# A change to a kernel

A Trainium2 kernel in Tile. Each change is traced through the code before it is run; then its result is given, and at the end why.

## The inputs

From the reference program:

~~~python
D_MODEL = 1024
BATCH = 1
SEQ = 2048
DEPTH = 2
GRID_W = 64
CTX_LEN = 256
N_MIXERS = 3
NORM_EPS = 1e-6
A_WIDTH = 2 * D_MODEL
A_CHUNK = 128
A_GROUPS = 8
B_WIDTH = 2 * D_MODEL
B_WINDOWS = (2, 4, 8, 16)
B_GROUP_W = B_WIDTH // len(B_WINDOWS)
C_HEAD_DIM = 64
C_Q_HEADS = D_MODEL // C_HEAD_DIM
C_KV_HEADS = C_Q_HEADS // 4
C_GROUP = C_Q_HEADS // C_KV_HEADS
C_QW = C_Q_HEADS * C_HEAD_DIM
C_KVW = C_KV_HEADS * C_HEAD_DIM
C_WINDOW = 128
C_BLOCK = 128
ROPE_THETA = 10000.0
kernel_name = 'hybrid_gmlp_pool_swa_prefix_dit'
_first_inputs = setup_inputs
_narrow_inputs = setup_inputs
~~~

The reference program's inputs, by name, type and shape:

~~~text
x: float32 [1, 2048, 1024]
c: float32 [1, 1024]
ctx: float32 [1, 256, 1024]
c_ctx: float32 [1024]
ada_w: float32 [2, 1024, 3072]
ada_b: float32 [2, 3072]
norm_g: float32 [2, 1024]
final_g: float32 [1024]
gmlp_w_in: float32 [1, 1024, 6144]
gmlp_vnorm_g: float32 [1, 2048]
gmlp_vnorm_b: float32 [1, 2048]
gmlp_w_s: float32 [1, 8, 128, 128]
gmlp_b_s: float32 [1, 8, 128]
gmlp_w_out: float32 [1, 2048, 1024]
pool_w_in: float32 [1, 1024, 4096]
pool_w_grp: float32 [1, 4, 512, 512]
pool_scale: float32 [1, 2048]
pool_w_out: float32 [1, 2048, 1024]
attn_w_in: float32 [0, 1024, 2560]
attn_sink: float32 [0, 16]
attn_w_out: float32 [0, 1024, 1024]
~~~

## The kernel

This version passes the check below.

~~~python
from collections import deque
from contextlib import ExitStack
from functools import partial
import numpy as np
import concourse.bass as bass
import concourse.tile as tile
from concourse import mybir
from concourse.masks import make_identity
from concourse._compat import with_exitstack
F32 = mybir.dt.float32
F32R = mybir.dt.float32r
AF = mybir.ActivationFunctionType
ALU = mybir.AluOpType
P = 128
D = 1024
L = 2048
KD = D // P
NC = 16
TB = 512
W2 = 2 * TB
WIN = (2, 4, 8, 16)
EPS = 1e-6
SMALL = (("c", KD), ("ada_b0", 24), ("ada_b1", 24), ("norm_g0", KD), ("norm_g1", KD),
         ("vn_g", NC), ("vn_b", NC), ("pool_scale", NC), ("final_g", KD))
NPAIR = 9
LAST = ((W2 - 8, 388), (W2 + 380, 388), (W2 + 768, 256))
class Stream:
    LEAD = 4
    def __init__(self):
        self.jobs, self.ready, self.loaded, self.made, self.ahead, self.end = [], {}, 0, 0, 3, 10 ** 6
    def add(self, *jobs):
        self.jobs.extend(jobs)
        return list(range(len(self.jobs) - len(jobs), len(self.jobs)))
    def make(self, n=1):
        for _ in range(n):
            n = min(len(self.jobs), self.end)
            while self.loaded < min(n, self.made + 1 + self.LEAD):
                load = self.jobs[self.loaded][0]
                if load is not None:
                    load()
                self.loaded += 1
            if self.made < n:
                self.ready[self.made] = self.jobs[self.made][1]()
                self.made += 1
    def get(self, i):
        self.make(max(0, i + self.ahead + 1 - self.made))
        return self.ready[i]
@with_exitstack
def hybrid_kernel(ctx: ExitStack, tc: tile.TileContext, a: dict):
    nc = tc.nc
    cst = ctx.enter_context(tc.tile_pool(name="cst", bufs=1))
    big = ctx.enter_context(tc.tile_pool(name="big", bufs=1))
    pair_pool = ctx.enter_context(tc.tile_pool(name="pair", bufs=NPAIR))
    sp = ctx.enter_context(tc.tile_pool(name="sp", bufs=2))
    ps = ctx.enter_context(tc.tile_pool(name="ps", bufs=8, space=bass.MemoryType.PSUM))
    dram = ctx.enter_context(tc.tile_pool(name="dram", bufs=1, space=bass.MemoryType.DRAM))
    wf_d = dram.tile([8, 2, P, 2, 4, P], F32, name="wf_d")
    t_d = dram.tile([8, 2, P, W2], F32, name="t_d")
    x1_d = dram.tile([KD, P, L], F32, name="x1_d")
    x2_d = dram.tile([KD, P, W2], F32, name="x2_d")
    v_d = dram.tile([2, 8, P, 8, 2 * P], F32, name="v_d")
    y_d = dram.tile([2, 8, 7, P, TB], F32, name="y_d")
    to_d = dram.tile([8, 2, P, W2], F32, name="to_d")
    y1_d = dram.tile([8, 7, P, TB - 4], F32, name="y1_d")
    y2_d = dram.tile([NC, P, W2 + 8], F32, name="y2_d")
    tp_d = dram.tile([8, 2, P, W2], F32, name="tp_d")
    bt_d = dram.tile([8, P, 2 * P], F32, name="bt_d")
    BIG = {"A": 6, "V": 4, "Q": 2, "X": 2}
    def bigtile(tag, dtype=F32R, name="big"):
        return big.tile([P, W2 * 2], dtype, name=name, tag=tag, bufs=BIG[tag])
    wk = None
    WK = {}
    def work(tag, width=512):
        return wk.tile([P, WK[tag][0]], F32, name=tag, tag=tag, bufs=WK[tag][1])[:, 0:width]
    def bank(name="ps"):
        return ps.tile([P, 512], F32, name=name, tag="ps")
    def part(pair, *idx):
        return tuple(t[idx] for t in pair)
    every = slice(None)
    def mm3(out, w, x, first, last, onto=False):
        nc.tensor.matmul(out, w[0], x[0], start=first and not onto, stop=False, skip_group_check=onto)
        nc.tensor.matmul(out, w[0], x[1], start=False, stop=False, skip_group_check=onto)
        nc.tensor.matmul(out, w[1], x[0], start=False, stop=last, skip_group_check=onto)
    def put(pair, src):
        nc.scalar.copy(pair[0], src)
        nc.vector.tensor_sub(pair[1], src, pair[0].bitcast(F32))
    side = deque()
    def do_side(n=1000):
        for _ in range(min(n, len(side))):
            side.popleft()()
    st = Stream()
    def st_load(dst, src):
        st.last = nc.sync.dma_start(dst, src).ins
    def load(dst, src):
        with tc.issue_after(st.last):
            nc.sync.dma_start(dst, src)
    def new_pair():
        return (pair_pool.tile([P, 512], F32R, name="whi", tag="whi"),
                pair_pool.tile([P, 512], F32R, name="wlo", tag="wlo"))
    RAW = {}
    def raw_tile():
        return RAW["pool"].tile([P, W2], F32, name="raw", tag="raw")
    def split(src):
        p = part(new_pair(), every, slice(0, src.shape[1]))
        put(p, src)
        return p
    def half_jobs(src, step=W2):
        box = []
        def load():
            box.append(raw_tile())
            for o in range(0, W2, step):
                st_load(box[0][:, o:o + step], src()[:, o:o + step])
        return (load, lambda: split(box[0][:, 0:512])), (None, lambda: split(box[0][:, 512:W2]))
    def halves(src, step=W2):
        return st.add(*half_jobs(src, step))
    ORDER = (1, 2, 4, 6, 7, 5, 3)
    def unit_jobs(q):
        m = {}
        def load():
            r1, r2 = r = [raw_tile(), raw_tile()]
            for kh in range(2):
                st_load(r[kh], q(kh))
            m["b"] = r1[:, 0:512], r1[:, 512:W2], r2[:, 0:512], r2[:, 512:W2]
        def j1():
            return split(m["b"][0])
        def j2():
            return split(m["b"][2])
        def j4():
            b11, b12, b21, b22 = m["b"]
            nc.vector.tensor_sub(b11, b12, b11)
            m["t2"] = work("t2")
            nc.vector.tensor_sub(m["t2"], b22, b11)
            nc.vector.tensor_sub(b21, b21, m["t2"])
            return split(b21)
        def j7():
            b11, b12, b21, b22 = m["b"]
            nc.vector.tensor_sub(b12, b22, b12)
            return split(b12)
        return [(load, j1), (None, j2), (None, j4), (None, lambda: split(m["t2"])), (None, j7),
                (None, lambda: split(m["b"][0])), (None, lambda: split(m["b"][3]))]
    def unit_jobs_made(c, q):
        src = ((q, 0, 0), (q, 1, 0), (t_d, 1, 0), (t_d, 1, 1), (t_d, 0, 1), (t_d, 0, 0), (q, 1, 1))
        jobs, box = [], []
        for i, (t, kh, nh) in enumerate(src):
            o = (i % 2) * 512
            def load(i=i, o=o, t=t, kh=kh, nh=nh):
                if i % 2 == 0:
                    box.append(raw_tile())
                src = t_d[c, kh] if t is t_d else q(kh)
                st_load(box[-1][:, o:o + 512], src[:, nh * 512:nh * 512 + 512])
            jobs.append((load, lambda i=i, o=o: split(box[i // 2][:, o:o + 512])))
        return jobs
    def two_units(u, g, mixed):
        n = 3 if mixed else len(ORDER)
        i = st.add(*u[:n], *g[:n], *u[n:], *g[n:])
        m = len(ORDER) + n
        return dict(zip(ORDER, i[:n] + i[2 * n:m])), dict(zip(ORDER, i[n:2 * n] + i[m:]))
    def wf(c, kh):
        return wf_d[c, kh].rearrange("p h k n -> p (h k n)")
    half = []
    def half_job(src):
        box = []
        def load():
            if not half:
                t = raw_tile()
                half.extend((t[:, 512:W2], t[:, 0:512]))
            box.append(half.pop())
            st_load(box[0], src())
        return st.add((load, lambda: split(box[0])))[0]
    def fusion_jobs(g):
        rhs, lhs = [], [[], []]
        for kh in range(2):
            for cc in range(4):
                if kh == 0 and cc % 2 == 0:
                    rhs += halves(lambda cc=cc: a["pool_grp"][g, cc // 2], 512 if g == 0 and cc == 0 else W2)
                lhs[kh].append(half_job(lambda kh=kh, cc=cc: a["pool_wpT"][g, cc, :, kh * 512:kh * 512 + 512]))
        return rhs, lhs
    VORDER = (1, 2, 6, 7, 5, 3, 4)
    def v_jobs():
        out = []
        for n in range(2):
            row, low, last = [None] * 4, [None] * 4, [None] * 4
            both = []
            def first(k, n=n, row=row):
                def load():
                    r = raw_tile()
                    st_load(r, a["g_wv"][n, k])
                    row[k] = r[:, 0:512], r[:, 512:W2]
                return load, lambda: split(row[k][0])
            def second(k, n=n, low=low, both=both):
                def load():
                    if k % 2 == 0:
                        both.append(raw_tile())
                    low[k] = both[-1][:, (k % 2) * 512:(k % 2) * 512 + 512]
                    st_load(low[k], a["g_wv"][n, k + 4, :, 0:512])
                return load, lambda: split(low[k])
            def sixth(k, n=n, row=row, low=low, last=last):
                def load():
                    last[k] = work("s")
                    st_load(last[k], a["g_wv"][n, k + 4, :, 512:W2])
                def make():
                    b11, b12 = row[k]
                    nc.vector.tensor_sub(b11, b12, b11)
                    t2 = work("t2")
                    nc.vector.tensor_sub(t2, last[k], b11)
                    nc.vector.tensor_sub(low[k], low[k], t2)
                    return split(t2)
                return load, make
            def seventh(k, row=row, last=last):
                def make():
                    b12 = row[k][1]
                    nc.vector.tensor_sub(b12, last[k], b12)
                    return split(b12)
                return None, make
            made = {1: first, 2: second, 6: sixth, 7: seventh,
                    5: lambda k, row=row: (None, lambda: split(row[k][0])),
                    3: lambda k, last=last: (None, lambda: split(last[k])),
                    4: lambda k, low=low: (None, lambda: split(low[k]))}
            out.append({pn: st.add(*[made[pn](k) for k in range(4)]) for pn in VORDER})
        return out
    def ug_jobs():
        return [two_units(unit_jobs(lambda kh, c=c: a["g_wu"][c, kh]), unit_jobs(lambda kh, c=c: a["g_wg"][c, kh]), False)
                for c in range(8)]
    CORDER = (1, 2, 6, 5, 7, 3, 4)
    def co_jobs(y, w, t, n):
        src = {1: lambda k: w(k, 0)[:, 0:512], 2: lambda k: w(k, 1)[:, 0:512], 3: lambda k: w(k, 1)[:, 512:W2],
               5: lambda k: t[k, 0][:, 0:512], 7: lambda k: t[k, 0][:, 512:W2],
               4: lambda k: t[k, 1][:, 0:512], 6: lambda k: t[k, 1][:, 512:W2]}
        def two(k, pn):
            box = []
            def load():
                box.append(raw_tile())
                st_load(box[0][:, 0:n], y(k, pn))
                st_load(box[0][:, 512:W2], src[pn](k))
            return (load, lambda: split(box[0][:, 0:n])), (None, lambda: split(box[0][:, 512:W2]))
        return {pn: [st.add(*two(k, pn)) for k in range(8)] for pn in CORDER}
    def c0_jobs(pb):
        return co_jobs(lambda k, pn: y_d[pb, k, pn - 1], lambda k, h: a["g_wo"][2 * k + h], to_d, TB)
    def y1_job(c, t0, n, pair):
        box = []
        def load():
            box.append(work("g", n))
            st_load(box[0], y2_d[c, :, t0 - W2 + 8:t0 - W2 + 8 + n])
        def make():
            p = pair()
            put(p, box[0])
            return p
        return load, make
    def c1_jobs():
        return co_jobs(lambda k, pn: y1_d[k, pn - 1], lambda k, h: a["p_wo"][k + 8 * h], tp_d, TB - 4)
    def c2_jobs(t0, n):
        held = []
        def y(c):
            def pair():
                if c % 4 == 0:
                    tag = ("V", "V", "Q", "X")[c // 4]
                    held.append((bigtile(tag), bigtile(tag)))
                return part(held[c // 4], every, slice((c % 4) * 512, (c % 4) * 512 + n))
            return st.add(y1_job(c, t0, n, pair))
        def w(c, h):
            return [half_job(lambda: a["p_wo"][c][:, h * 512:h * 512 + 512])]
        ys, ws = [], [[], []]
        for c in range(NC):
            ys += y(c)
            ws[0] += w(c, 0)
        for c in range(NC):
            ws[1] += w(c, 1)
        return ys, ws
    jf = [fusion_jobs(g) for g in range(4)]
    jv, jug, jc0 = [], [], []
    for b in (0, 2):
        jv.append(v_jobs())
        jug.append(ug_jobs())
        jc0.append(c0_jobs(b // 2))
    def pg_jobs():
        return [two_units(unit_jobs_made(c, partial(wf, c)),
                          unit_jobs(lambda kh, c=c: a["p_wg"][c, kh]), False) for c in range(8)]
    FIRST = ((0, TB - 4), (TB - 4, TB - 4))
    jpg = [pg_jobs()]
    jc1 = c1_jobs()
    jpg.append(pg_jobs())
    jc2 = [c2_jobs(*s) for s in LAST]
    l0_stack = ExitStack()
    RAW["pool"] = l0_stack.enter_context(tc.tile_pool(name="raw0", bufs=6))
    wk = l0_stack.enter_context(tc.tile_pool(name="wk0", bufs=1))
    WK.update(g=(512, 9), s=(512, 4), th=(512, 1), t2=(512, 2), ra=(512, 1), x=(512, 2), bw=(3 * P, 1))
    st.ahead, st.LEAD = 4, 6
    st.end = jpg[0][0][1][ORDER[0]]
    st.get(0)
    smalls = cst.tile([P, sum(w for _, w in SMALL)], F32, name="smalls")
    nc.gpsimd.dma_start(smalls, a["smalls"])
    small, o = {}, 0
    for name, w in SMALL:
        small[name] = smalls[:, o:o + w]
        o += w
    c_sb, vg, vb, psc, fg = (small[n] for n in ("c", "vn_g", "vn_b", "pool_scale", "final_g"))
    ada_b = [small[f"ada_b{i}"] for i in range(2)]
    norm_g = [small[f"norm_g{i}"] for i in range(2)]
    ident = cst.tile([P, P], F32, name="ident")
    make_identity(nc, ident)
    ones = cst.tile([P, P], F32, name="ones")
    nc.gpsimd.memset(ones, 1.0)
    nhalf = cst.tile([P, 8], F32, name="nhalf")
    nc.gpsimd.memset(nhalf, -0.5)
    warm = bank("warm")
    for i in range(10):
        nc.tensor.matmul(warm[:, 0:P], ones, ones, start=True, stop=True)
    th8 = cst.tile([P, KD], F32, name="th8")
    nc.scalar.activation(th8, c_sb, AF.Tanh, scale=0.5)
    cond = cst.tile([P, KD], F32, name="cond")
    nc.vector.scalar_tensor_tensor(cond, th8, 1.0, c_sb, ALU.add, ALU.mult)
    nc.vector.tensor_scalar_mul(cond, cond, 0.5)
    mod = [cst.tile([P, 24], F32, name=f"mod{i}") for i in range(2)]
    acol = [cst.tile([P, KD], F32, name=f"acol{i}") for i in range(2)]
    def ahead(n, fetch, places=2):
        got = []
        def get(i):
            while len(got) < min(n, i + 1 + places):
                got.append(fetch(len(got)))
            return got[i]
        return get
    def ada_steps(i, g0, ng, raw, acc_tile):
        box = []
        cols = slice(g0 * P, (g0 + ng) * P)
        def fetch(k):
            r = raw()[:, 0:ng * P]
            load(r, a["ada_w"][i, k, :, cols])
            return r
        row = ahead(KD, fetch, 1)
        def step(k):
            if k == 0:
                box.append(acc_tile())
            acc = box[0][:, 0:ng * P]
            r = row(k)
            if k == 0:
                nc.vector.tensor_scalar_mul(acc, r, cond[:, 0:1])
            else:
                nc.vector.scalar_tensor_tensor(acc, r, cond[:, k:k + 1], acc, ALU.mult, ALU.add)
        def last():
            acc = box[0]
            pm = bank("pm")
            for m in range(ng):
                nc.tensor.matmul(pm[:, m:m + 1], acc[:, m * P:(m + 1) * P], ones[:, 0:1], start=True, stop=True)
            s = slice(g0, g0 + ng)
            nc.vector.tensor_add(mod[i][:, s], pm[:, 0:ng], ada_b[i][:, s])
            if g0 < 16 <= g0 + ng:
                nc.vector.scalar_tensor_tensor(acol[i], mod[i][:, KD:2 * KD], 1.0, norm_g[i], ALU.add, ALU.mult)
        return [partial(row, 0)] + [partial(step, k) for k in range(KD)] + [last]
    def ada_late(i, *gs):
        return [f for g in gs for t in (ada_steps(i, g, 4, lambda: work("x"), lambda: work("ra")),)
                for f in t[:-1] + [rest] * 4 + t[-1:]]
    def rsqrt(out, v, tmp):
        pw, cols = v.shape
        power = nc.gpsimd.tensor_tensor(out, v, nhalf[:pw, 0:cols], ALU.pow).ins
        nc.vector.tensor_mul(tmp, out, out)
        nc.vector.tensor_mul(tmp, tmp, v)
        nc.vector.tensor_scalar(tmp, tmp, -0.5, 1.5, ALU.mult, ALU.add)
        nc.vector.tensor_mul(out, out, tmp)
        return power
    class Rms:
        def __init__(self, n, acc, sq):
            self.n, self.acc_tag, self.sq_tag = n, acc, sq
        def square(self, x, first):
            n = self.n
            if first:
                self.acc = work(self.acc_tag, n)
                nc.scalar.activation(self.acc, x, AF.Square)
            else:
                sq = work(self.sq_tag, n)
                nc.scalar.activation(sq, x, AF.Square)
                nc.vector.tensor_add(self.acc, self.acc, sq)
        def root(self):
            n = self.n
            nt = (n + P - 1) // P
            pc = bank("pss")
            for t in range(nt):
                w = min(P, n - t * P)
                nc.tensor.matmul(pc[:w, t:t + 1], self.acc[:, t * P:t * P + w], ones[:, 0:1], start=True, stop=True)
            msq = sp.tile([P, 4], F32, name="msq")
            self.r = sp.tile([P, 4], F32, name="r0")
            tmp = sp.tile([P, 4], F32, name="r1")
            for lo_t, hi_t, w in ((0, n // P, P), (n // P, nt, n % P)):
                if hi_t > lo_t:
                    s = slice(lo_t, hi_t)
                    nc.vector.tensor_scalar(msq[:w, s], pc[:w, s], 1.0 / D, EPS, ALU.mult, ALU.add)
                    self.pow = rsqrt(self.r[:w, s], msq[:w, s], tmp[:w, s])
        def diagonals(self):
            n = self.n
            self.dg = []
            for o in range(0, n, P):
                w = min(P, n - o)
                dg = self.acc[:w, o:o + w]
                nc.vector.tensor_scalar_mul(dg, ident[:w, :w], self.r[:w, o // P:o // P + 1])
                self.dg.append(dg)
        def spread(self, keep=False):
            n = self.n
            pr = bank("pr")
            for t, dg in enumerate(self.dg):
                w = min(P, n - t * P)
                nc.tensor.matmul(pr[:, t * P:t * P + w], ones[:w, :], dg, start=True, stop=True)
            if keep:
                self.out = pr[:, 0:n]
                return
            self.out = sp.tile([P, 512], F32, name="rrow", tag="rrow", bufs=2)[:, 0:n]
            nc.scalar.copy(self.out, pr[:, 0:n])
        def steps(self, row):
            def step(d):
                self.square(row(d), d == 0)
            return [partial(step, d) for d in range(KD)] + [self.root, self.diagonals, self.spread]
    def src0(b):
        return lambda d: a["xT"][d, :, b * TB:(b + 1) * TB]
    def src1(b):
        return lambda d: x1_d[d, :, b * TB:(b + 1) * TB]
    def fetched_rms(src, n, acc, sq, wait=0, kept=None):
        rms = Rms(n, acc, sq)
        def fetch(d):
            x = work(sq if kept is None else "g", n)
            load(x, src(d))
            if kept is not None:
                kept.append(x)
            return x
        row = ahead(KD, fetch, 1)
        def step(d):
            x = row(d)
            if d == 0 or kept is not None:
                rms.square(x, d == 0)
            else:
                nc.scalar.activation(x, x, AF.Square)
                nc.vector.tensor_add(rms.acc, rms.acc, x)
        pause = [lambda: None] * wait
        return rms, ([partial(row, 0)] + [partial(step, d) for d in range(KD)] + pause
                     + [rms.root] + pause + [rms.diagonals] + pause + [rms.spread])
    QN = {"A11": "A", "A12": "A", "A22": "A", "S1": "V", "S3": "V", "S2": "Q", "S4": "X"}
    class Rows:
        def __init__(self, i, src, rms):
            self.i, self.src, self.rms, self.q = i, src, rms, {}
        def quarter(self, name, k):
            if name not in self.q:
                tag = QN[name]
                self.q[name] = (bigtile(tag, name=name), bigtile(tag, name=name))
            return part(self.q[name], every, slice(k * 512, k * 512 + 512))
        def fetch(self, half, d, tile_of):
            x = tile_of()
            load(x, self.src[half](d))
            return x
        def modulate(self, half, d, x):
            i = self.i
            nc.vector.tensor_mul(x, x, self.rms[half].out)
            nc.scalar.activation(x, x, AF.Identity, bias=mod[i][:, d:d + 1], scale=acol[i][:, d:d + 1])
        def half_steps(self, half, rows=None):
            row = rows.__getitem__ if rows is not None else ahead(KD, lambda d: self.fetch(half, d, lambda: work("g")))
            def step(d):
                x = row(d)
                self.modulate(half, d, x)
                put(self.quarter(f"A{half + 1}{d // 4 + 1}", d % 4), x)
            return [partial(row, 0)] + [partial(step, d) for d in range(KD)]
        def sum_steps(self, tile_of):
            xs = {}
            def fetch(k):
                xs[k] = [self.fetch(h, kh * 4 + k, tile_of) for h in range(2) for kh in range(2)]
            def mods(k):
                if k < 3:
                    fetch(k + 1)
                for j, x in enumerate(xs[k]):
                    self.modulate(j // 2, (j % 2) * 4 + k, x)
            def one(k):
                h11, h12, h21, h22 = xs[k]
                for name, x in (("A11", h11), ("A12", h12), ("A22", h22)):
                    put(self.quarter(name, k), x)
                s = h22
                nc.vector.tensor_add(s, h21, h22)
                put(self.quarter("S1", k), s)
            def two(k):
                h11, h12, h21, s = xs[k]
                nc.vector.tensor_sub(s, s, h11)
                put(self.quarter("S2", k), s)
                nc.vector.tensor_sub(h21, h11, h21)
                put(self.quarter("S3", k), h21)
            def three(k):
                h11, h12, h21, s = xs[k]
                nc.vector.tensor_sub(h12, h12, s)
                put(self.quarter("S4", k), h12)
            return [partial(fetch, 0)] + [partial(f, k) for k in range(4) for f in (mods, one, two, three)]
        def rest_steps(self, rows, others):
            xs = {}
            def one(k):
                xs[k] = others[k], others[4 + k]
                for kh, x in enumerate(xs[k]):
                    self.modulate(1, kh * 4 + k, x)
                put(self.quarter("A22", k), xs[k][1])
            def two(k):
                h21, s = xs[k]
                nc.vector.tensor_add(s, h21, s)
                put(self.quarter("S1", k), s)
                nc.vector.tensor_sub(s, s, rows[k])
                put(self.quarter("S2", k), s)
            def three(k):
                h21 = xs[k][0]
                nc.vector.tensor_sub(h21, rows[k], h21)
                put(self.quarter("S3", k), h21)
            def four(k):
                t, u = work("g"), work("g")
                for x, name in ((t, "A12"), (u, "S2")):
                    hi, lo = self.quarter(name, k)
                    nc.vector.tensor_add(x, hi.bitcast(F32), lo.bitcast(F32))
                nc.vector.tensor_sub(t, t, u)
                put(self.quarter("S4", k), t)
            return ([partial(f, k) for k in range(4) for f in (one, two, three)],
                    [partial(four, k) for k in range(4)])
        def operand(self, name):
            return [self.quarter(name, k) for k in range(4)]
    NAME = {1: "A11", 6: "S2", 2: "A12", 7: "S3", 4: "A22", 5: "S1", 3: "S4"}
    def unit(rows, idx, dest, done):
        o11, o12, o21, o22 = dest
        held = []
        def step(pn, pace=1):
            w = st.get(idx[pn])
            x = rows.operand(NAME[pn])
            b = bank("pu")
            for k in range(4):
                mm3(b, part(w, every, slice(k * P, (k + 1) * P)), x[k], k == 0, k == 3)
            if pn == 1:
                nc.scalar.copy(o12, b)
            elif pn == 2:
                nc.vector.tensor_add(o11, o12, b)
                done(0)
            elif pn == 4:
                held.append(b)
            elif pn == 6:
                nc.vector.tensor_add(o12, o12, b)
            elif pn == 7:
                nc.vector.tensor_add(o22, o12, b)
                nc.vector.tensor_add(o21, o22, held[0])
                done(2)
            elif pn == 5:
                nc.vector.tensor_add(o22, o22, b)
                nc.vector.tensor_add(o12, o12, b)
                done(3)
            else:
                nc.vector.tensor_add(o12, o12, b)
                done(1)
            do_side(pace)
        return step
    def fuse(g):
        for kh in range(2):
            pf = [bank("pf") for _ in range(4)]
            for cc in range(4):
                x = st.get(rhs_lhs(g)[0][cc])
                w = st.get(rhs_lhs(g)[1][kh][cc])
                for k in range(4):
                    mm3(pf[k], part(w, every, slice(k * P, (k + 1) * P)), x, cc == 0, cc == 3)
                for f in plan.pop(0):
                    f()
            for kk in range(4):
                t = work("s")
                nc.scalar.copy(t, pf[kk])
                nc.gpsimd.dma_start(
                    wf_d[(g % 2) * 4:(g % 2) * 4 + 4, kh, :, g // 2, kk, :].rearrange("j p n -> p j n"),
                    t.rearrange("p (j n) -> p j n", j=4))
    def rhs_lhs(g):
        return jf[g]
    def sum_quarters(dst, q):
        box = []
        def fetch():
            for kh in range(2):
                for o in (0, 512):
                    box.append(work(("x", "x", "ra", "th")[len(box)]))
                    nc.gpsimd.dma_start(box[-1], q(kh)[:, o:o + 512])
        def sums():
            b11, b12, b21, b22 = box
            tc.keep_in_program_order(nc.vector.tensor_sub(b11, b12, b11))
            nc.vector.tensor_sub(b12, b22, b12)
            nc.vector.tensor_sub(b22, b22, b11)
            nc.vector.tensor_sub(b21, b21, b22)
            for j in range(4):
                nc.gpsimd.dma_start(dst[j // 2, :, (j % 2) * 512:(j % 2) * 512 + 512], box[j])
        return [fetch, sums]
    def spaced(jobs):
        return [g for fetch, sums in jobs for g in (fetch, rest, rest, sums, rest)]
    def rest():
        pass
    xbig, xb = [], []
    def row_start(d):
        if d == len(xb):
            if d % 4 == 0:
                xbig.append(bigtile("X", F32, "xb"))
            xb.append(xbig[-1][:, (d % 4) * 512:(d % 4) * 512 + 512])
            load(xb[d], src0(0)(d))
        return xb[d]
    def bias_steps():
        box = []
        def fetch(q):
            box[:] = [work(tag) for tag in ("x", "x", "ra", "th")]
            nc.gpsimd.dma_start(box[2], a["w_sT"][:, q * 512:q * 512 + 512])
            nc.gpsimd.dma_start(box[3], a["b_s"][:, q * 512:q * 512 + 512].broadcast_to([P, 512]))
        def make(q):
            wsT, bsb = box[2:]
            pw = bank("pw")
            nc.tensor.matmul(pw, ones, wsT, start=True, stop=True)
            for i in range(2):
                for g in range(2):
                    for h in range(2):
                        c, o = 2 * (4 * q + 2 * i + g) + h, (2 * i + g) * P
                        nc.vector.scalar_tensor_tensor(
                            box[i][:, (2 * g + h) * P:(2 * g + h + 1) * P], pw[:, o:o + P], vb[:, c:c + 1],
                            bsb[:, o:o + P], ALU.mult, ALU.add)
                nc.gpsimd.dma_start(bt_d[4 * q + 2 * i:4 * q + 2 * i + 2].rearrange("g p n -> p g n"),
                                    box[i].rearrange("p (g n) -> p g n", g=2))
        return [f for q in range(2) for f in (partial(fetch, q), rest, rest, partial(make, q), rest, rest)]
    rms0 = [Rms(TB, "ra", "x")]
    ada = ada_steps(0, 0, 16, lambda: bigtile("V", F32, "araw"), lambda: bigtile("V", F32, "aacc"))
    rs = rms0[0].steps(row_start)
    rows = Rows(0, [src0(0), src0(1)], rms0)
    others = []
    rms, steps = fetched_rms(src0(1), TB, "ra", "x", 0, others)
    rms0.append(rms)
    late = rows.rest_steps(xb, others)
    halfs = rows.half_steps(0, xb)
    plan = [[] for _ in range(32)]
    def place(steps, at):
        for f, i in zip(steps, at):
            plan[i].append(f)
    place(rs, (0, 0, 1, 2, 3, 4, 5, 6, 10, 12, 13))
    place(ada, (1, 2, 4, 6, 8, 10, 12, 14, 16, 18))
    place(steps, (12, 14, 15, 16, 17, 18, 19, 20, 21, 24, 25, 26))
    place(halfs, (18, 19, 19, 20, 20, 21, 21, 22, 22))
    place(late[0], (27, 27, 28, 28, 29, 29, 30, 30, 31))
    for g in range(4):
        fuse(g)
    side.extend(late[0][9:])
    def v_phase(pb, rows):
        st.ahead, st.LEAD = 0, 4
        bst = sp.tile([P, 8, 4, 6], F32, name="bst", tag="bst", bufs=1)
        def finish(i, n, t, src):
            nc.scalar.activation(t, src, AF.Gelu_apprx_tanh)
            nc.vector.bn_stats(bst[:, i, n, :], t)
            nc.gpsimd.dma_start(v_d[pb, 2 * n:2 * n + 2, :, i, :].rearrange("c p n -> p c n"),
                                t.rearrange("p (c n) -> p c n", c=2))
        for n in range(2):
            pa = [bank("pa") for _ in range(4)]
            pv = {}
            o = {}
            for pn in VORDER:
                idx, x = jv[pb][n][pn], rows.operand(NAME[pn])
                for t in range(4):
                    if pn in (1, 6, 7, 4):
                        p, onto = pa[t], pn != 1
                    else:
                        onto = pn == 3
                        if not onto:
                            pv[t] = bank("pv")
                        p = pv[t]
                    for k in range(4):
                        mm3(p, part(x[k], every, slice(t * P, (t + 1) * P)), st.get(idx[k]), k == 0, k == 3, onto)
                    st.make()
                    if pn in (1, 6, 5):
                        o[t, pn] = work("g")
                        nc.scalar.copy(o[t, pn], p)
                    elif pn == 2:
                        nc.vector.tensor_add(o[t, 1], o[t, 1], p)
                        finish(t, 2 * n, o[t, 1], o[t, 1])
                        if t == 3:
                            pv = {}
                    elif pn == 3:
                        nc.vector.tensor_add(o[t, 6], o[t, 6], p)
                        finish(t, 2 * n + 1, o[t, 6], o[t, 6])
                    elif pn == 4:
                        u = work("g")
                        finish(4 + t, 2 * n, u, p)
                    if pn == 5:
                        nc.vector.tensor_add(o[t, 5], o[t, 5], pa[t])
                        finish(4 + t, 2 * n + 1, o[t, 5], o[t, 5])
                    do_side(2 if pb == n == 0 and pn < 3 else 1)
        mv = sp.tile([P, 8, 2], F32, name="mv", tag="mv", bufs=1)
        for i in range(8):
            nc.vector.bn_aggr(mv[:, i, :], bst[:, i].rearrange("p a b -> p (a b)"))
        ve, rs, rt, sh = (sp.tile([P, 8], F32, name=nm, tag=nm, bufs=1) for nm in ("ve", "rs", "rt", "sh"))
        nc.vector.tensor_scalar_add(ve, mv[:, :, 1], EPS)
        rsqrt(rs, ve, rt)
        nc.vector.scalar_tensor_tensor(sh, mv[:, :, 0], -1.0, rs, ALU.mult, ALU.mult)
        return mv, rs, sh
    def spatial(pb, stats):
        mv, rs, sh = stats
        box = {}
        def fetch(c):
            bw = work("bw", 3 * P)
            load(bw[:, 0:P], a["w_sT"][:, c * P:(c + 1) * P])
            load(bw[:, P:3 * P], bt_d[c])
            vt = []
            for h in range(2):
                vt.append(raw_tile())
                load(vt[h], v_d[pb, c, :, 4 * h:4 * h + 4, :].rearrange("p t n -> p (t n)"))
            box[c] = bw, vt
        def normalise(c):
            for i in range(8):
                v = box[c][1][i // 4][:, (i % 4) * 2 * P:(i % 4 + 1) * 2 * P]
                if i % 2:
                    nc.scalar.activation(v, v, AF.Identity, bias=sh[:, i:i + 1], scale=rs[:, i:i + 1])
                else:
                    nc.vector.tensor_scalar(v, v, mv[:, i, 0:1], rs[:, i:i + 1], ALU.subtract, ALU.mult)
        def mix(c):
            bw, vt = box.pop(c)
            out = {}
            for h in range(2):
                for j in range(2):
                    p = bank("psp")
                    for t in range(4):
                        nc.tensor.matmul(p[:, t * P:(t + 1) * P], vt[h][:, t * 2 * P + j * P:t * 2 * P + (j + 1) * P],
                                         bw[:, 0:P], start=True, stop=True)
                    s = work("s")
                    nc.vector.scalar_tensor_tensor(
                        s.rearrange("p (t m) -> p t m", t=4), p.rearrange("p (t m) -> p t m", t=4),
                        vg[:, 2 * c + j:2 * c + j + 1],
                        bw[:, P + j * P:2 * P + j * P].rearrange("p (o m) -> p o m", o=1).broadcast_to([P, 4, P]),
                        ALU.mult, ALU.add)
                    out[2 * h + j] = s
            return out
        return fetch, normalise, mix
    def row_sums(bb, k, y, t):
        for pn, out, p, q, op in ((5, t[0], y[2], y[3], ALU.add), (6, t[1], t[0], y[0], ALU.subtract),
                                  (7, y[2], y[0], y[2], ALU.subtract), (3, t[2], y[1], t[1], ALU.subtract)):
            nc.vector.tensor_tensor(out, p, q, op)
            nc.gpsimd.dma_start(y_d[bb, k, pn - 1], out)
    def b_phase0(bb, rows, stats):
        st.ahead = 4
        left = [112]
        def pace():
            left[0] -= 1
            return -(-len(side) // (left[0] + 1))
        fetch, normalise, mix = spatial(bb, stats)
        fetch(0)
        normalise(0)
        for c in range(8):
            gu = [work("g") for _ in range(4)]
            u = unit(rows, jug[bb][c][0], gu, lambda j: nc.scalar.activation(gu[j], gu[j], AF.Gelu_apprx_tanh))
            for i, pn in enumerate(ORDER):
                u(pn, pace())
                if i == 3:
                    ss = mix(c)
            for j in (0, 2, 3, 1):
                nc.vector.tensor_mul(ss[j], ss[j], gu[j])
            gt = [work("g") for _ in range(4)]
            def gate(j):
                nc.scalar.activation(gt[j], gt[j], AF.Silu)
                nc.vector.tensor_mul(ss[j], ss[j], gt[j])
                if j != 2:
                    nc.gpsimd.dma_start(y_d[bb, c, (0, 1, None, 3)[j]], ss[j])
            g = unit(rows, jug[bb][c][1], gt, gate)
            for i, pn in enumerate(ORDER):
                g(pn, pace())
                if c < 7 and i == 0:
                    fetch(c + 1)
                if c < 7 and i == 3:
                    normalise(c + 1)
            side.appendleft(partial(row_sums, bb, c, ss, gt))
        do_side()
    def residual(d, x, po, gate, turns=True):
        g = gate[:, 16 + d:17 + d]
        if d % 2 == 0 or not turns:
            nc.vector.scalar_tensor_tensor(x, po, g, x, ALU.mult, ALU.add)
        else:
            t = work("th", x.shape[1])
            nc.scalar.activation(t, po, AF.Copy, scale=g)
            nc.vector.tensor_add(x, x, t)
    def c_pairs(jobs, tokens, n, x_src, gate, tiles, store):
        st.ahead, st.LEAD = 4, 8
        total, steps = len(side), 0
        xs, pa, pv = {}, [], []
        def fetch(h, nh, tags):
            for i in range(4):
                x = work(tags[i], n)
                nc.gpsimd.dma_start(x, x_src[nh * 4 + i, :, tokens[h]:tokens[h] + n])
                xs[h, nh, i] = x
        def onto(h, nh, banks, last):
            for i in range(4):
                d, x = nh * 4 + i, xs[h, nh, i]
                nc.vector.scalar_tensor_tensor(x, banks[i][:, 0:n], gate[:, 16 + d:17 + d], x, ALU.mult, ALU.add)
                if last:
                    nc.gpsimd.dma_start(store[d, :, tokens[h]:tokens[h] + n], x)
        use = {1: ((0, 0), 0), 2: ((0, 0), 1), 6: ((0, 1), 0), 5: ((1, 1), 0), 7: ((1, 1), 1), 3: ((0, 1), 1), 4: ((1, 0), 1)}
        begin = {1: 0, 6: 0, 5: 1, 4: 1}
        for pn in CORDER:
            chain = pa if pn in (1, 6, 7, 4) else pv
            if pn in (1, 2, 5):
                chain[:] = [bank("po") for _ in range(4)]
            for k in range(8):
                y, w = (st.get(i) for i in jobs[pn][k])
                for i in range(4):
                    mm3(chain[i][:, 0:n], part(w, every, slice(i * P, (i + 1) * P)), y,
                        k == 0, k == 7, pn in (6, 7, 4, 3))
                if k == 3 and pn in begin:
                    fetch(*use[pn][0], tiles[begin[pn]])
                steps += 1
                do_side(total * steps // 56 - (total - len(side)))
            onto(*use[pn][0], chain, use[pn][1])
        st.LEAD = 4
    def c_phase0(pb):
        c_pairs(jc0[pb], (pb * W2, pb * W2 + TB), TB, a["xT"], mod[0], (("s",) * 4, ("x", "x", "ra", "th")), x1_d)
    tsum = [sum_quarters(t_d[c], partial(wf, c)) for c in range(8)]
    tsum_p = [sum_quarters(tp_d[k], lambda h, k=k: a["p_wo"][k + 8 * h]) for k in range(8)]
    tsum_o = [sum_quarters(to_d[k], lambda h, k=k: a["g_wo"][2 * k + h]) for k in range(8)]
    side.extend(late[1] + bias_steps())
    stats = v_phase(0, rows)
    do_side()
    rms0 = []
    for b in (2, 3):
        rms, steps = fetched_rms(src0(b), TB, "ra", "x", 5)
        rms0.append(rms)
        side.extend(steps)
    side.extend(spaced(tsum_o) + ada_late(0, 16, 20) + ada_late(1, 0, 4, 8))
    b_phase0(0, rows, stats)
    rows = Rows(0, [src0(2), src0(3)], rms0)
    sums = rows.sum_steps(lambda: work("g"))
    side.extend(sums)
    c_phase0(0)
    do_side()
    side.extend(spaced(tsum))
    stats = v_phase(1, rows)
    do_side()
    rms1 = []
    for b in (0, 1):
        rms, steps = fetched_rms(src1(b), TB, "ra", "x", 8)
        rms1.append(rms)
        side.extend(steps)
    side.extend(spaced(tsum_p) + ada_late(1, 12, 16, 20))
    b_phase0(1, rows, stats)
    rows = Rows(1, [src1(0), src1(1)], rms1)
    sums = rows.sum_steps(lambda: work("g"))
    side.extend(sums)
    c_phase0(1)
    do_side()
    l0_stack.close()
    st.end = len(st.jobs)
    RAW["pool"] = ctx.enter_context(tc.tile_pool(name="raw1", bufs=4))
    wk = ctx.enter_context(tc.tile_pool(name="wk1", bufs=1))
    WK.update(pc=(1048, 4), sw=(1048, 2), g=(512, 6), th=(512, 1), ra=(512, 1), x=(512, 2), t2=(512, 1))
    cst1 = ctx.enter_context(tc.tile_pool(name="cst1", bufs=1))
    keep = cst1.tile([P, NC, 16], F32, name="keep")
    keep_g = cst1.tile([P, NC, 8], F32, name="keep_g")
    edge_l = cst1.tile([P, 4, 8], F32, name="edge_l")
    edge_r = cst1.tile([P, 4, 8], F32, name="edge_r")
    for i, w in enumerate(WIN):
        for t in range(w // 2):
            nc.gpsimd.memset(edge_l[:, i, t:t + 1], w / (t + w // 2))
        for t in range(w // 2 - 1):
            nc.gpsimd.memset(edge_r[:, i, t:t + 1], w / (w - 1 - t))
    def pool_steps(bb, c, pc):
        lo, no = (16, W2 - 8) if bb == 0 else (8, W2 + 8)
        gi = c // 4
        win = WIN[gi]
        box = [pc, 1, lo - win // 2 + 1, lo + no + win // 2 - 1]
        steps = []
        def add():
            cur, width, a0, a1 = box
            dst = work("sw", 1048)
            if width == 1:
                nc.vector.tensor_add(dst[:, a0:a1], cur[:, a0 - 1:a1 - 1], cur[:, a0:a1])
            else:
                hh = width // 2
                a0, a1 = a0 + hh, a1 - hh
                nc.vector.tensor_add(dst[:, a0:a1], cur[:, a0 - hh:a1 - hh], cur[:, a0 + hh:a1 + hh])
            box[:] = [dst, 2 * width, a0, a1]
        def last():
            cur = box[0]
            if bb == 0:
                nc.vector.tensor_mul(cur[:, lo:lo + win // 2], cur[:, lo:lo + win // 2], edge_l[:, gi, :win // 2])
            elif win > 2:
                e, m = lo + no, win // 2 - 1
                nc.vector.tensor_mul(cur[:, e - m:e], cur[:, e - m:e], edge_r[:, gi, :m])
            mx = pc[:, lo:lo + no]
            nc.vector.scalar_tensor_tensor(mx, cur[:, lo:lo + no], 1.0 / win, mx, ALU.mult, ALU.subtract)
        w = 1
        while w < win:
            steps.append(add)
            w *= 2
        return steps + [last]
    def gated(bb, c, pc, g1, g2, first, tiles):
        s, y = psc[:, c:c + 1], pc[:, 16:W2 + 16]
        n2 = TB - 8 if bb == 0 else TB
        nc.vector.scalar_tensor_tensor(y[:, 0:TB], y[:, 0:TB], s, g1, ALU.mult, ALU.mult)
        nc.vector.scalar_tensor_tensor(y[:, TB:TB + n2], y[:, TB:TB + n2], s, g2[:, 0:n2], ALU.mult, ALU.mult)
        if bb == 0:
            nc.gpsimd.tensor_copy(keep_g[:, c, :], g2[:, n2:TB])
            if c < 8:
                return
            n, k = TB - 4, c - 8
            y11, y21, y12, y22 = (p[:, 16 + h * n:16 + (h + 1) * n] for p in (first, pc) for h in range(2))
            t = [x[:, 0:n] for x in tiles]
            for pn, out, p, q, op in ((1, y11, None, None, None), (2, y12, None, None, None), (4, y22, None, None, None),
                                      (5, t[0], y21, y22, ALU.add), (6, t[1], t[0], y11, ALU.subtract),
                                      (7, t[2], y11, y21, ALU.subtract), (3, t[3], y12, t[1], ALU.subtract)):
                if op is not None:
                    nc.vector.tensor_tensor(out, p, q, op)
                nc.gpsimd.dma_start(y1_d[k, pn - 1], out)
        else:
            e = pc[:, 8:16]
            nc.vector.scalar_tensor_tensor(e, e, s, keep_g[:, c, :], ALU.mult, ALU.mult)
            nc.gpsimd.dma_start(y2_d[c], pc[:, 8:W2 + 16])
    def b_phase1(bb, rows):
        st.ahead = 4
        for c in range(8):
            pcs = [work("pc", 1048) for _ in range(2)]
            for pc, cc in zip(pcs, (c, c + 8)):
                if bb == 0:
                    nc.gpsimd.memset(pc[:, 0:16], 0.0)
                else:
                    nc.gpsimd.tensor_copy(pc[:, 0:16], keep[:, cc, :])
                    nc.gpsimd.memset(pc[:, 1040:1048], 0.0)
            dest = [pcs[j % 2][:, 16 + (j // 2) * TB:16 + (j // 2) * TB + TB] for j in range(4)]
            def pooled(j):
                if j == 1 or j == 2:
                    i = j % 2
                    cc = c + 8 * i
                    if bb == 0:
                        nc.gpsimd.tensor_copy(keep[:, cc, :], pcs[i][:, 1024:1040])
                    side.extendleft(reversed(pool_steps(bb, cc, pcs[i])))
            u = unit(rows, jpg[bb][c][0], dest, pooled)
            for pn in ORDER:
                u(pn)
            gt = [work("g") for _ in range(4)]
            def gate(j):
                nc.scalar.activation(gt[j], gt[j], AF.Silu)
            g = unit(rows, jpg[bb][c][1], gt, gate)
            for pn in ORDER:
                g(pn, 2)
            side.extendleft(partial(gated, bb, c + 8 * i, pcs[i], gt[i], gt[2 + i], pcs[0], gt) for i in (1, 0))
        do_side()
    def final_out(rms, x, d, t0, n, eng):
        nc.vector.scalar_tensor_tensor(x, x, fg[:, d:d + 1], rms.out, ALU.mult, ALU.mult)
        eng.dma_start(a["out"][d, :, t0:t0 + n], x)
    b_phase1_side = []
    rms1 = []
    for b in (2, 3):
        rms, steps = fetched_rms(src1(b), TB, "ra", "x", 8)
        rms1.append(rms)
        b_phase1_side += steps
    side.extend(b_phase1_side)
    b_phase1(0, rows)
    rows = Rows(1, [src1(2), src1(3)], rms1)
    wide = []
    def half_wide():
        if not wide:
            t = work("pc", 1048)
            wide.extend((t[:, 524:524 + 512], t[:, 0:512]))
        return wide.pop()
    sums = rows.sum_steps(half_wide)
    side.extend(sums)
    c_pairs(jc1, [t0 for t0, n in FIRST], FIRST[0][1], x1_d, mod[1], (("g",) * 4, ("x", "x", "ra", "th")), x2_d)
    def final_steps(t0, n):
        src = lambda d: x2_d[d, :, t0:t0 + n]
        rms, steps = fetched_rms(src, n, "ra", "x", 5)
        def fetch(d):
            x = work("x", n)
            load(x, src(d))
            return x
        row = ahead(KD, fetch)
        return steps + [(lambda d=d: final_out(rms, row(d), d, t0, n, nc.gpsimd)) for d in range(KD)]
    for s in FIRST:
        side.extend(final_steps(*s))
    b_phase1(1, rows)
    st.ahead = 4
    for j, (t0, n) in enumerate(LAST):
        iy, iw = jc2[j]
        tiles = [work(tag, 1048) for tag in ("pc", "pc", "pc", "sw")]
        xt = [tiles[d // 2][:, (d % 2) * n:(d % 2) * n + n] for d in range(KD)]
        rms = Rms(n, "ra", "x")
        last = j == len(LAST) - 1
        for dh in range(2):
            for d in range(4 * dh, 4 * dh + 4):
                nc.scalar.dma_start(xt[d], x1_d[d, :, t0:t0 + n])
            po = [bank("po") for _ in range(4)]
            for c in range(0, NC, 2):
                for i in range(4):
                    for cc in (c, c + 1):
                        mm3(po[i][:, 0:n], part(st.get(iw[dh][cc]), every, slice(i * P, (i + 1) * P)), st.get(iy[cc]),
                            cc == 0, cc == NC - 1)
                    if i % 2:
                        do_side(1)
            for i in range(4):
                d = 4 * dh + i
                residual(d, xt[d], po[i][:, 0:n], mod[1], not last)
                rms.square(xt[d], d == 0)
        do_side()
        engs = (nc.sync, nc.scalar) if last else (nc.gpsimd, nc.gpsimd)
        pause = [] if last else [lambda: None] * 3
        side.extend(pause + [rms.root] + pause + [rms.diagonals] + pause + [partial(rms.spread, last)]
                    + [partial(final_out, rms, xt[d], d, t0, n, engs[d % 2]) for d in range(KD)])
    do_side()
def _layouts(i):
    def cols(v):
        return v.reshape(-1, P).T
    w = i["gmlp_w_in"][0]
    pw = i["pool_w_in"][0]
    def quarters(m):
        return m.reshape(2, 4, P, 2, 8, P).transpose(4, 0, 2, 3, 1, 5).reshape(8, 2, P, W2)
    def neighbours(m):
        return m.reshape(2, 4, P, 8, 2, P).transpose(3, 0, 2, 4, 1, 5).reshape(8, 2, P, W2)
    r = {
        "xT": i["x"][0].T.reshape(KD, P, L),
        "ada_w": i["ada_w"].reshape(2, KD, P, 3 * D),
        "g_wu": neighbours(w[:, 0:2048]),
        "g_wv": w[:, 2048:4096].reshape(8, P, 2, W2).transpose(2, 0, 1, 3),
        "g_wg": neighbours(w[:, 4096:6144]),
        "g_wo": i["gmlp_w_out"][0].reshape(NC, P, D),
        "w_sT": i["gmlp_w_s"][0].transpose(2, 0, 1).reshape(P, 8 * P),
        "b_s": i["gmlp_b_s"][0].reshape(1, 8 * P),
        "pool_wpT": pw[:, 0:2048].T.reshape(4, 4, P, W2),
        "pool_grp": i["pool_w_grp"][0].reshape(4, 2, 2, P, 512).transpose(0, 1, 3, 2, 4).reshape(4, 2, P, W2),
        "p_wg": quarters(pw[:, 2048:4096]),
        "p_wo": i["pool_w_out"][0].reshape(NC, P, D),
    }
    s = {"c": i["c"][0], "vn_g": i["gmlp_vnorm_g"][0], "vn_b": i["gmlp_vnorm_b"][0],
         "pool_scale": i["pool_scale"][0], "final_g": i["final_g"]}
    for j in range(2):
        s[f"ada_b{j}"], s[f"norm_g{j}"] = i["ada_b"][j], i["norm_g"][j]
    r["smalls"] = np.concatenate([cols(s[name]) for name, _ in SMALL], axis=1)
    return r
def kernel(**inputs):
    import numpy as _np
    import concourse.bacc as _bacc
    import concourse.tile as _tile
    from concourse import mybir as _mybir
    from concourse.bass_utils import run_bass_kernel_spmd as _run
    nc = _bacc.Bacc("TRN2", target_bir_lowering=False, num_devices=1, dynamic_dma_scratch_size=4096)
    arrays, aps = {}, {}
    for name, v in _layouts({k: _np.asarray(v) for k, v in inputs.items()}).items():
        v = _np.ascontiguousarray(v)
        arrays[f"in_{name}"] = v
        aps[name] = nc.dram_tensor(f"in_{name}", v.shape, _mybir.dt.from_np(v.dtype), kind="ExternalInput").ap()
    aps["out"] = nc.dram_tensor("out_0", (KD, P, L), F32, kind="ExternalOutput").ap()
    with _tile.TileContext(nc) as tc:
        hybrid_kernel(tc, aps)
    r = _run(nc, [arrays], core_ids=[0])
    out = r.results[0]["out_0"]
    return _np.ascontiguousarray(out.reshape(D, L).T)[None]
~~~

## The check

Each version is built for the chip and then run in the instruction-level simulator with its race detector on. The run must end, and the outputs must be finite and agree with the reference within bounds. A version can fail by a data race, a semaphore race, a deadlock, NaN or inf, wrong values, a read of memory that it has not written, or a refusal by the build. The simulator fills memory that was never written with NaN and refuses most reads of bytes that still belong to an earlier tile. Tile gives a tile its slot at its first write; tiles of one tag take their slots in the order in which the code first writes them, while other ready work may be reordered; a deadlock over slots is found when the kernel is built.

## Change 1, to the kernel above

~~~diff
--- before.py
+++ after.py
@@ -85,6 +85,12 @@
         nc.scalar.copy(pair[0], src)
         nc.vector.tensor_sub(pair[1], src, pair[0].bitcast(F32))
     side = deque()
+    def evenly(places):
+        left = [places]
+        def pace():
+            left[0] -= 1
+            return -(-len(side) // (left[0] + 1))
+        return pace
     def do_side(n=1000):
         for _ in range(min(n, len(side))):
             side.popleft()()
@@ -723,10 +729,7 @@
             nc.gpsimd.dma_start(y_d[bb, k, pn - 1], out)
     def b_phase0(bb, rows, stats):
         st.ahead = 4
-        left = [112]
-        def pace():
-            left[0] -= 1
-            return -(-len(side) // (left[0] + 1))
+        pace = evenly(112)
         fetch, normalise, mix = spatial(bb, stats)
         fetch(0)
         normalise(0)
@@ -799,7 +802,7 @@
     tsum = [sum_quarters(t_d[c], partial(wf, c)) for c in range(8)]
     tsum_p = [sum_quarters(tp_d[k], lambda h, k=k: a["p_wo"][k + 8 * h]) for k in range(8)]
     tsum_o = [sum_quarters(to_d[k], lambda h, k=k: a["g_wo"][2 * k + h]) for k in range(8)]
-    side.extend(late[1] + bias_steps())
+    side.extend(late[1] + bias_steps() + spaced(tsum_o))
     stats = v_phase(0, rows)
     do_side()
     rms0 = []
@@ -807,7 +810,7 @@
         rms, steps = fetched_rms(src0(b), TB, "ra", "x", 5)
         rms0.append(rms)
         side.extend(steps)
-    side.extend(spaced(tsum_o) + ada_late(0, 16, 20) + ada_late(1, 0, 4, 8))
+    side.extend(ada_late(0, 16, 20) + ada_late(1, 0, 4))
     b_phase0(0, rows, stats)
     rows = Rows(0, [src0(2), src0(3)], rms0)
     sums = rows.sum_steps(lambda: work("g"))
@@ -819,10 +822,10 @@
     do_side()
     rms1 = []
     for b in (0, 1):
-        rms, steps = fetched_rms(src1(b), TB, "ra", "x", 8)
+        rms, steps = fetched_rms(src1(b), TB, "ra", "x", 5)
         rms1.append(rms)
         side.extend(steps)
-    side.extend(spaced(tsum_p) + ada_late(1, 12, 16, 20))
+    side.extend(spaced(tsum_p) + ada_late(1, 8, 12))
     b_phase0(1, rows, stats)
     rows = Rows(1, [src1(0), src1(1)], rms1)
     sums = rows.sum_steps(lambda: work("g"))
@@ -898,6 +901,7 @@
             nc.gpsimd.dma_start(y2_d[c], pc[:, 8:W2 + 16])
     def b_phase1(bb, rows):
         st.ahead = 4
+        pace = evenly(112)
         for c in range(8):
             pcs = [work("pc", 1048) for _ in range(2)]
             for pc, cc in zip(pcs, (c, c + 8)):
@@ -916,13 +920,13 @@
                     side.extendleft(reversed(pool_steps(bb, cc, pcs[i])))
             u = unit(rows, jpg[bb][c][0], dest, pooled)
             for pn in ORDER:
-                u(pn)
+                u(pn, pace())
             gt = [work("g") for _ in range(4)]
             def gate(j):
                 nc.scalar.activation(gt[j], gt[j], AF.Silu)
             g = unit(rows, jpg[bb][c][1], gt, gate)
             for pn in ORDER:
-                g(pn, 2)
+                g(pn, max(2, pace()))
             side.extendleft(partial(gated, bb, c + 8 * i, pcs[i], gt[i], gt[2 + i], pcs[0], gt) for i in (1, 0))
         do_side()
     def final_out(rms, x, d, t0, n, eng):
@@ -934,7 +938,7 @@
         rms, steps = fetched_rms(src1(b), TB, "ra", "x", 8)
         rms1.append(rms)
         b_phase1_side += steps
-    side.extend(b_phase1_side)
+    side.extend(b_phase1_side + ada_late(1, 16, 20))
     b_phase1(0, rows)
     rows = Rows(1, [src1(2), src1(3)], rms1)
     wide = []
~~~

### Trace

1. Hunks in order.
 - `evenly(places)`: a closure counting down places and returning `-(-len(side) // (left[0] + 1))`. It touches only `side`.
 - `b_phase0`: the local pacer becomes `evenly(112)`.
 - `spaced(tsum_o)` moves into the side queue of `v_phase(0, ...)`. Tags x, x, ra, th; DRAM `to_d`.
 - The side queue of `b_phase0(0)` loses tsum_o and group 8 of `ada_late(1, ...)`.
 - `fetched_rms(src1(b), ..., 5)` in place of 8: fewer empty steps.
 - The side queue of `b_phase0(1)` gets groups 8, 12 of layer 1 in place of 12, 16, 20.
 - `b_phase1`: `u(pn, pace())` in place of pace 1, and `g(pn, max(2, pace()))` in place of 2. This governs when the pool steps run (tag sw, 2 slots).
 - The side queue of `b_phase1(0)` gains `ada_late(1, 16, 20)`: x and ra of wk1, a PSUM bank, `mod[1]`.

2. `evenly` in `b_phase0`. The formula and the 112 are the old ones: 8 channels × 2 units × 7 products. `side` is the same deque object, and nothing rebinds it. No difference.

3. tsum_o in `v_phase(0)`. Queue: `late[0][9:]` 3, `late[1]` 4, `bias_steps` 2 × 6 = 12, tsum_o 8 × 5 = 40, so 59 in all. Places: 56, of which eight run two, so 64 pops, and `do_side()` follows. Does S4 still come in time for product 3? Its steps stay at the front, so yes. Do the slots clash? bias_steps and tsum use x, x, ra, th strictly one after another, each finished before the next fetch; v_phase itself uses g, s and t2. `to_d` is written from `a["g_wo"]`, an input, and read later by `c0_jobs`, so writing it earlier only widens the margin. Closed.

4. ada groups. Is `acol[1]` formed from complete columns? Its condition `g0 < 16 <= g0 + ng` holds at g0 = 12. Columns 8 to 11 come from group 8, queued before 12 in the same phase, and 12 to 15 are written by the `tensor_add` just above. Columns 0 to 7 came in `b_phase0(0)`. `b_phase0(1)` ends in `do_side()`, ahead of the first layer-1 `modulate` in `sum_steps`. The gate columns 16 to 23 come in `b_phase1(0)`, whose closing `do_side()` precedes `c_pairs(jc1, ..., mod[1], ...)`. Nothing reads a column unwritten. In wk1 the tags x (2) and ra (1) exist, and the ada steps follow the rms steps in order.

5. Fewer pauses, 5 for 8: `pause` holds only empty lambdas, and the dependencies come from the tiles. Closed.

6. The pacer in `b_phase1`. In `u(pn, pace())` the argument is evaluated before `step` runs, therefore before `done` pushes pool steps. With `side` empty, pace is `-(-0 // n)` = 0 and `do_side(0)` pops nothing. The old constant 1 would pop a freshly pushed step. Question: does an empty queue ever meet a push, and does that harm?

7. What a push holds. ORDER is (1, 2, 4, 6, 7, 5, 3). `pooled(2)` at product 7 pushes pool steps of channel c; `pooled(1)` at product 3 pushes those of c + 8 in front of whatever remains. Each `add` does `dst = work("sw", 1048)`; sw has 2 slots. Steps for c: 2 for c < 4 (one add), 3 for c = 4..7 (two adds). For c + 8: 4, then 5 (four adds). If only the closing `last` of channel c is overtaken, it writes no new sw tile and may be scheduled forward. If an `add` of channel c is overtaken, its new sw tile comes behind those of c + 8.

8. `b_phase1(0)`. Queue: two rms of 1 + 8 + 8 + 1 + 8 + 1 + 8 + 1 = 36, so 72, plus ada 2 × 14 = 28, total 100. Each c pops 7 + 14 = 21 at paces 1 and 2, and gains 2 + 4 + 2 gated = 8 (c < 4) or 3 + 5 + 2 = 10. Ends of c = 0..6: 87, 74, 61, 48, 37, 26, 15. At c = 7, 14 places remain: paces 2, 1, 1, 1 leave 10; product 7 has pace 1, so the first add runs; product 5 pops 2. Both adds run before product 3 on every trip. Safe here.

9. `b_phase1(1)`. `c_pairs(jc1)` empties its queue at step 56. Then `final_steps` twice: 1 + 8 + 5 + 1 + 5 + 1 + 5 + 1 = 27, plus 8 outputs = 35, so 70. The length stays below the places left, so pace is 1 in u while the queue is not empty.
 - c = 0..3, each +8 − 21: 57, 44, 31, 18.
 - c = 4: 18 + 10 − 21 = 7.
 - c = 5: products 1, 2, 4, 6 leave 3; product 7 pushes 3 and pops 1 (first add), 5 left; product 5 pops the second add, 4 left; product 3 pushes 5 and pops 1, 8 left. The g unit pops 2 four times and reaches 0. Two gated steps are pushed: 2.
 - c = 6: products 1 and 2 pop the two gated steps, leaving 0. Products 4 and 6 have pace 0. Product 7: pace evaluated at length 0 gives 0; `pooled(2)` pushes add, add, last for channel 6 (window 4), and `do_side(0)` runs none. Product 5: length 3, pace 1, so the first add runs. Product 3: pace 1 from length 2; five steps for channel 14 (window 16) go in front of the remaining add and last.

10. Slots at c = 6. Call the tiles a1, a2 (channel 6) and b1..b4 (channel 14). Code order of first writes: a1, b1, b2, b3, b4, a2. a1 and b1 occupy the two slots. b2 needs one. b1 is read by the instruction that writes b2, so it cannot be freed. a1 is read by the instruction writing a2, so it is freed only after a2. a2's first write follows b2's in the tag's order. b2 waits for a1's release, which waits for a2, which waits behind b2: a cycle. Could reordering save it? The reader of a1 is itself a first write of an sw tile, so its place is fixed. In the earlier version product 7 popped a1's add and product 5 a2's, so only `last` was overtaken.

11. Remaining: `max(2, pace())` in g never falls below the old 2. No new operand has a doubtful engine or memory. No values are altered by the pacing itself.

12. Weighing: the moved ada and tsum_o work is ordered properly. The zero pace at product 7 of c = 6 in `b_phase1(1)` leaves a two-slot cycle on tag sw, independent of timing, since `side` lengths are fixed while tracing. The forecast is that the build stops on a deadlock over slots before any value is compared.

Verdict before the run: it deadlocks (chance of passing: 4 in 100).

### Result

The version deadlocked.

~~~text
DeadlockException: Deadlock detected!
Tile pc_20059 (needed by I-20063, InstDMACopy from kernel.py::974) is waiting for a slot of tag 'pc' (without tag= or offset=, a tile's tag is its name) of pool 'wk1' (bufs=4); all of that tag's slots are held by pc_19430, pc_19431, pc_19742, pc_19743.
Tile sw_19605 (needed by I-19606, InstTensorTensor from kernel.py::864) is waiting for a slot of tag 'sw' (without tag= or offset=, a tile's tag is its name) of pool 'wk1' (bufs=2); all of that tag's slots are held by sw_19557, sw_19579.
Tile g_19969 (needed by I-19970, InstDMACopy from kernel.py::99) is waiting for a slot of tag 'g' (without tag= or offset=, a tile's tag is its name) of pool 'wk1' (bufs=6); all of that tag's slots are held by g_19581, g_19582, g_19583, g_19584, g_19893, g_19894.
Tile whi_20265 (needed by I-20267, InstTensorCopy from kernel.py::85) is waiting for a slot of tag 'whi' (without tag= or offset=, a tile's tag is its name) of pool 'pair' (bufs=9); all of that tag's slots are held by whi_20077, whi_20089, whi_20122, whi_20134, whi_20165, whi_20177, whi_20210, whi_20222, whi_20253.
Tile raw_20347 (needed by I-20348, InstDMACopy from kernel.py::99) is waiting for a slot of tag 'raw' (without tag= or offset=, a tile's tag is its name) of pool 'raw1' (bufs=4); all of that tag's slots are held by raw_20208, raw_20251, raw_20296, raw_20335.
If the tiles on a line above must be live at the same time, raise bufs= for their tag or give some of them another tag.
  line 1035, in kernel: with _tile.TileContext(nc) as tc:
~~~

## Trying a fix

Steps 9 and 10 found this fault. The `sw` line names it: sw_19605 is b2 of channel 14, and sw_19557 and sw_19579, holding both slots, are a1 and b1. The `pc`, `g`, `whi` and `raw` lines are likely work queued behind that cycle.

~~~diff
--- before.py
+++ after.py
@@ -921,5 +921,5 @@
             u = unit(rows, jpg[bb][c][0], dest, pooled)
             for pn in ORDER:
-                u(pn, pace())
+                u(pn, max(1, pace()))
             gt = [work("g") for _ in range(4)]
             def gate(j):
~~~

With a floor of 1, product 7 runs the first add and product 5 the second before channel c + 8 pushes its steps, so only `last` is overtaken. In `b_phase1(1)` the pops again match the passing kernel's. The new floor needs no space. The remaining risk is a fault hidden behind this one, in the moved `tsum_o` or ada groups; their slots and column order check out, so a pass is likely. Chance of passing: 90 in 100.

The patched version passed the check.

The run confirms that a floor of 1 removes the slot deadlock found by the build. It does not prove each moved group alone, and the patched version was not run on a chip. The patch cures the fault for the check and keeps the computed pace above the floor. It gives up only the idle places of the `u` unit. Another place to mend would be `step`, taking the pace after `done`.

## Why change 1 failed

First writes of one tag keep code order, as the check's statement says. When the first `add` of channel c has run and the second is put off past those of channel c + 8, the tile that the first wrote keeps one of the two `sw` slots until the second has read it. The second writes a later tile, which cannot overtake, and the chain of channel c + 8 needs both slots to go on.

The argument `pace()` is taken before `done` pushes. The constant pace of 1 protected these lines: product 7 and product 5 each popped a step after the push.

On a chip. The build stops while the instructions are being ordered, so no program exists and nothing reaches a chip.

The trace in hindsight. The forecast was right. Steps 6, 9 and 10 decided it: pace 0 at product 7 of c = 6 in `b_phase1(1)`, then the order a1, b1, b2 on two slots.

The recount of 59, 64, 100, 70 and the run 57, 44, 31, 18, 7, 2 agrees. Step 8 slips near the end of `b_phase1(0)`: at product 5 of c = 6 the queue holds 24 steps with 23 places left, so the pace is 2 and that trip pops 22, not 21. It ends at 14, not 15, and the first paces of c = 7 are 1, 1, 1, 1, not 2, 1, 1, 1. They still leave 10, so its conclusion, safe there, stands.

The patched version keeps the moved `tsum_o` and ada groups and the shorter pauses, which agrees with steps 3 to 5 for the simulator, though no run tested each alone. No second fault was named.

To carry over. When a constant pop count is replaced by one computed from the queue's length, find each trip on which the new count is below the old one, as where it is taken from an empty queue just before a step pushes work. Then check whether a later push at the front splits a chain that takes slots of a small tag.
